# A change to a kernel

A Trainium2 kernel in raw Bass. Each change is traced through the code before it is run; then its result is given, and at the end why.

## The inputs

From the reference program:

~~~python
D_MODEL = 1024
BATCH = 1
SEQ = 256
DEPTH = 1
DEC_BATCH = 8
DEC_SEQ = 1
PAST_LEN = 2048
PAGE_SIZE = 128
EPS = 1e-6
GDN_HEADS = 8
GDN_DK = 128
GDN_DV = 128
CONV_W = 4
GDN_CHUNK = 64
MLA_HEADS = 8
Q_LORA = 512
KV_LORA = 512
NOPE_DIM = 128
ROPE_DIM = 64
V_DIM = 128
ROPE_THETA = 10000.0
Q_BLOCK = 128
MLA_SCALE = (NOPE_DIM + ROPE_DIM) ** -0.5
D_FF = 4 * D_MODEL
QKV_WIDTH = GDN_HEADS * (2 * GDN_DK + GDN_DV)
Z_WIDTH = GDN_HEADS * GDN_DV
LATENT_WIDTH = KV_LORA + ROPE_DIM
GATE_WIDTH = 2 * D_MODEL
OFF_Z = QKV_WIDTH
OFF_BETA = OFF_Z + Z_WIDTH
OFF_DECAY = OFF_BETA + GDN_HEADS
OFF_QDOWN = OFF_DECAY + GDN_HEADS
OFF_KVDOWN = OFF_QDOWN + Q_LORA
OFF_GATES = OFF_KVDOWN + LATENT_WIDTH
IN_WIDTH = OFF_GATES + GATE_WIDTH
IN_SPLITS = (OFF_Z, OFF_BETA, OFF_DECAY, OFF_QDOWN, OFF_KVDOWN, OFF_GATES)
kernel_name = 'hybrid_gdn_mla_gated_decoder_step'
~~~

The reference program's inputs, by name, type and shape:

~~~text
x_prompt: float32 [1, 256, 1024]
x_sample: float32 [8, 1, 1024]
cache_mla: float32 [1, 160, 128, 576]
state_gdn: float32 [1, 8, 8, 128, 128]
state_conv: float32 [1, 8, 3, 3072]
page_table: int32 [8, 16]
norm_mix: float32 [1, 1024]
w_in: float32 [1, 1024, 7248]
conv_w: float32 [1, 4, 3072]
a_log: float32 [1, 8]
dt_bias: float32 [1, 8]
gdn_norm: float32 [1, 128]
q_a_norm: float32 [1, 512]
w_uq: float32 [1, 512, 1536]
kv_a_norm: float32 [1, 512]
w_uk: float32 [1, 512, 1024]
w_uv: float32 [1, 512, 1024]
q_norm_nope: float32 [1, 128]
q_norm_rope: float32 [1, 64]
k_norm_nope: float32 [1, 128]
k_norm_rope: float32 [1, 64]
w_ya: float32 [1, 1024, 1024]
w_yb: float32 [1, 1024, 1024]
w_o: float32 [1, 1024, 1024]
norm_mlp: float32 [1, 1024]
w_up: float32 [1, 1024, 4096]
w_down: float32 [1, 4096, 1024]
~~~

## The kernel

This version passes the check below. Parts that the changes do not touch are left out, as marked.

~~~python
from contextlib import ExitStack
import numpy as np
import concourse.bass as bass
from concourse import mybir
F32 = mybir.dt.float32
F32R = mybir.dt.float32r
I32 = mybir.dt.int32
U16 = mybir.dt.uint16
ALU = mybir.AluOpType
ACT = mybir.ActivationFunctionType
AX = mybir.AxisListType.X
RMAX = bass.bass_isa.ReduceOp.max
P = 128
D = 1024
TP = 256
NS = 8
T = TP + NS
KC = D // P
H = 8
# ... lines 20 to 22 left out
ROPE = 64
# ... lines 24 to 26 left out
PAGES = PAST // PAGE
NT = NS * PAGES
NG = NT // 4
RING = 12
# ... lines 31 to 37 left out
CH = 128
# ... lines 39 to 45 left out
C_ID, C_BD, C_ROT, C_ONE = _col(P), _col(P), _col(P), _col(P)
# ... lines 47 to 99 left out
HP = H // 2
# ... lines 101 to 108 left out
PAIR_B = ["cs", "rwA", "rwB", "vt", "kt", "krow", "urow"]
# ... lines 110 to 113 left out
FRONT_B = [f"row{k}" for k in range(6)] + [f"pt{h}" for h in range(H)]
SIDE_A = FRONT_A + ["bg"] + [f"{n}_{b}" for b in range(HP) for n in PAIR_A]
SIDE_B = FRONT_B + [f"{n}_{b}" for b in range(HP) for n in PAIR_B]
# ... lines 117 to 119 left out
def a_count(name):
    return SIDE_A.index(name) + 1
# ... lines 122 to 131 left out
def build(nc, I, O):
    C_in, ctx = I["consts"], ExitStack()
    with ctx:
        sems = {}
        def S(name):
            if name not in sems:
                sems[name] = ctx.enter_context(nc.semaphore(name))
            return sems[name]
        taken = {}
        def place(name, shape, dt, off):
            off = (off + 31) // 32 * 32
            n = int(np.prod(shape[1:])) * 4
            taken[name] = (off, off + n)
            with ExitStack() as scope:
                if off:
                    scope.enter_context(nc.sbuf_tensor(f"below_{name}", [P, off // 4], F32))
                buffer = scope.enter_context(nc.sbuf_tensor(name, shape, dt))
            return buffer, off + n
# ... lines 150 to 156 left out
        decay_raw, o = place("decay_raw", [64, T], F32, o)
        cnew, o = place("cnew", [P, 4, NS], F32, o)
        snew, o = place("snew", [P, 64], F32, o)
# ... lines 160 to 173 stand in the diff
        wl, o = place("wl", [P, 2, 4, 512], F32R, o)
        kv, o = place("kv", [P, 4, T], F32, o)
        ch, o = place("ch", [P, 4, T], F32R, o)
# ... lines 177 to 181 left out
        vtok, _ = place("vtok", [P, 2, D], F32, QH)
        sq, o = place("sq", [P, 9, T], F32, o)
        XN = o
        xn, _ = place("xn", [P, KC, T], F32, o)
        qn, o = place("qn", [P, KC, T], F32, o)
        kn, o = place("kn", [P, KC, T], F32, o)
        qr, o = place("qr", [P, 4, T], F32, o)
        wmisc, _ = place("wmisc", [P, KC, 192], F32, taken["kn"][0])
        xtok, _ = place("xtok", [P, 3, D], F32, taken["ukh"][0])
        prow, _ = place("prow", [P, P], F32, taken["ukl"][0])
        assert o <= 212800, o
        w2h, _ = place("w2h", [P, 4, 512], F32R, QH)
        w2l, e = place("w2l", [P, 4, 512], F32R, taken["yb"][0])
        assert e <= PERSIST
        warm, _ = place("warm", [P, 640], F32, taken["qr"][0])
# ... lines 197 to 205 left out
        xeps, _ = place("xeps", [P, T], F32, taken["ukT67"][0])
# ... lines 207 to 210 left out
        qr64, o = place("qr64", [P, 4, NS], F32, o)
# ... lines 212 to 245 left out
        crope, o = place("crope", [P, RING, ROPE], F32, o)
        cTr, o = place("cTr", [P, 4, 512], F32, o)
        cTh, o = place("cTh", [P, 2, 4, P], F32R, o)
        cTl, o = place("cTl", [P, 2, 4, P], F32R, o)
        wuvf, e = place("wuvf", [P, 4, D], F32, taken["cTr"][0])
        assert e == o
        rpT, o = place("rpT", [P, 2 * P], F32, o)
        ksq, o = place("ksq", [P, 512], F32, o)
# ... lines 254 to 256 left out
        kss, o = place("kss", [P, 2, 4, H], F32, o)
        rk, o = place("rk", [P, 2, 4, H], F32, o)
        ssc, o = place("ssc", [P, 2, 4, H], F32, o)
# ... lines 260 to 272 stand in the diff
        TOP = 212800
        assert o <= taken["ukT01"][0], o
        oT, o = place("oT", [P, H, T], F32, WTS)
# ... lines 276 to 278 left out
        rwl, _ = place("rwl", [64, T], F32R, o)
# ... lines 280 to 292 left out
        lrh, _ = place("lrh", [P, T], F32R, o)
# ... lines 294 to 296 left out
        lsq, _ = place("lsq", [P, 4, T], F32, EARLY)
        scrow, _ = place("scrow", [24, 6, P], F32, e)
# ... lines 299 to 309 left out
        Xc, _ = place("Xc", [P, 4, 32], F32, taken["X_"][0])
        rhs_, _ = place("rhs_", [P, 2, CH], F32, taken["X_"][0])
        osq, _ = place("osq", [P, 2, T], F32, EARLY)
# ... lines 313 to 332 left out
        xsq, _ = place("xsq", [P, KC, T], F32, ATT)
        x2n, _ = place("x2n", [P, KC, T], F32, taken["mT"][0])
# ... lines 335 to 340 left out
        ps = ctx.enter_context(nc.psum_tensor("ps", [P, 8, 512], F32))
# ... lines 342 to 355 left out
        for g in range(2):
            front.append([(slice(0, 4), wuv[:, :, 512 * g:512 * g + 512])])
# ... lines 358 to 361 left out
        QP = BY_ACT.count(False)
# ... lines 363 to 375 left out
        SLOT = {0: 0, 1: 1, 3: 0, 6: 1, 7: 0, 8: 1, 9: 0, 10: 1}
        def hi_of(n):
# ... lines 378 to 390 stand in the diff
            return 8 * (j // 2) + 2 * b + j % 2
        def wait(eng, name, value):
            if not isinstance(value, int) or value > 0:
                eng.wait_ge(S(name), value)
        block = ctx.enter_context(nc.Block())
        @block.sync
        def _(sp):
            sp.dma_start(xtok[:, 0:2, :], I["x_prompt"][0].rearrange("(t p) n -> p t n", p=P)).then_inc(S("x_landed"), 16)
            sp.dma_start(xtok[0:NS, 2, :], I["x_sample"].rearrange("b s n -> (b s) n")).then_inc(S("x_landed"), 16)
            for n, parts in enumerate(front):
                if n == 4:
                    sp.wait_ge(S("pool_clear"), 1)
# ... lines 403 to 427 left out
            def page(u, n):
# ... lines 429 to 431 left out
                sp.dma_start(crope[:, u, :], rows_[:, LAT:LW]).then_inc(S(f"page_landed{u}"), 16)
            def turn(n):
                sp.wait_ge(S("planes_ready"), n - 1)
                wait(sp, "ct_raw", n - 1)
# ... lines 436 to 453 left out
            def pair_loads(b, k):
# ... lines 455 to 468 left out
                if k == 43:
                    sp.wait_ge(S("a_read"), a_count(f"out3_{b}"))
                    for s_ in range(NS):
                        sp.dma_start(O["gdn_sample"][0, s_, 2 * b:2 * b + 2].rearrange("h k v -> k h v"), sst[:, s_]).then_inc(S("gdn_out"), 16)
# ... lines 473 to 482 left out
            def front_loads(i):
                if i == 2:
                    sp.wait_ge(S("qrs_ready"), 1)
                    sp.dma_start(qr64[0:64, :, :], qr[64:128, :, TP:T]).then_inc(S("qr64_landed"), 16)
                    sp.dma_start(qr64[64:128, :, :], qr[0:64, :, TP:T]).then_inc(S("qr64_landed"), 16)
                if i == F_NOPE + 6:
                    sp.wait_ge(S("b_read"), b_count("row5"))
# ... lines 490 to 492 left out
                if i == F_END - 1:
                    sp.wait_ge(S("rows_out"), 48)
                    sp.wait_ge(S("a_read"), a_count(f"pv{H - 1}"))
# ... lines 496 to 501 left out
            for i in range(2 * NT):
                n = (i - 3) // 2 + RING - 8
                if i % 8 == 3 and i >= 16 and n < NT:
# ... lines 505 to 507 left out
                if i % 2 == 0 and i // 2 + 2 < NT:
# ... lines 509 to 513 left out
                if i == B_START + HP * B_SLOTS + 1:
                    z_load(0)
                    z_load(1)
# ... lines 517 to 524 stand in the diff
            def load(ns, r, src):
                sp.wait_ge(S("w_hi"), ns - 3 + 4 * r)
                sp.wait_ge(S("w_lo"), ns - 3 + 4 * r)
# ... lines 528 to 545 left out
            def y_out(t, half_):
                cols = slice(512 * half_, 512 * half_ + 512)
                dst = O["y_prompt"][0, P * t:P * t + P, cols] if t < 2 else O["y_sample"].rearrange("b s n -> (b s) n")[:, cols]
                sp.dma_start(dst, ytok[0:P if t < 2 else NS, t, cols]).then_inc(S("y_out"), 16)
# ... lines 550 to 565 left out
        def _(g):
            nc.gpsimd.memset(wmisc[:], 0.0).then_inc(S("pool_clear"), 1)
            pool_links = [0]
            def chunk_sum(k, c0, n):
                g.wait_ge(S("sq_ready"), k)
                while n > 1:
                    n //= 2
                    i = nc.gpsimd.tensor_tensor(sq[:, c0:c0 + n, :], sq[:, c0:c0 + n, :], sq[:, c0 + n:c0 + 2 * n, :], ALU.add)
# ... lines 574 to 576 left out
                        g.wait_ge(S("pool_link"), pool_links[0])
                i.then_inc(S("sq_summed"), 1)
            chunk_sum(1, 0, KC)
# ... lines 580 to 586 stand in the diff
            g.wait_ge(S("pool_clear"), 4)
            def group(gg, y):
                g.wait_ge(S("ms_ready"), gg + 1)
                nc.gpsimd.tensor_tensor(rk[:, y], kss[:, y], mhalf[:], ALU.pow).then_inc(S("rk_ready"), 1)
                g.wait_ge(S("s_ready"), gg + 1)
                nc.gpsimd.tensor_tensor(gate[:], mhalf[0:1, 0, 0:1], mhalf[0:1, 0, 0:1], ALU.add)
                nc.gpsimd.partition_all_reduce(smax[:].rearrange("p t h -> p (t h)"), ssc[:, y].rearrange("p t h -> p (t h)"), P, RMAX).then_inc(S("smax_ready"), 1)
            for gg in range(NG):
                group(gg, gg % 2)
        @block.scalar
        def _(act):
# ... lines 598 to 609 left out
            def hi(n):
# ... lines 611 to 614 left out
                nc.scalar.activation(hi_of(n), wraw[:, n % 4], ACT.Copy).then_inc(S("w_hi"), 1)
            def square(out, src, sem):
                nc.scalar.activation(out, src, ACT.Square).then_inc(S(sem), 1)
            def sqrt(rows_, w):
                act.wait_ge(S("side_read"), w)
                nc.scalar.activation(rsq[0:rows_, 1], rsq[0:rows_, 0], ACT.Sqrt).then_inc(S("sqrt_done"), 1)
            def drain(n, j, q, dst):
                act.wait_ge(S("chunk_done"), 4 * n + j + 1)
                nc.scalar.activation(dst, ps[:, q % 4, 0:T], ACT.Copy).then_inc(S("acc_act"), 1)
            def weigh_banks(n, q0, x, c0, col):
                for j in range(4):
# ... lines 626 to 630 left out
                    nc.scalar.activation(x[:, j, :], b_, ACT.Copy, scale=par[:, col + j:col + j + 1]).then_inc(S("acc_act"), 1)
# ... lines 632 to 657 left out
            nc.scalar.activation(ch[:], kv[:], ACT.Copy).then_inc(S("left_hi"), 1)
# ... lines 659 to 670 left out
            nc.scalar.activation(qdh[:], qd[:], ACT.Copy).then_inc(S("left_hi"), 1)
# ... lines 672 to 674 left out
            nc.scalar.activation(rsq[:, 1], rsq[:, 0], ACT.Sqrt).then_inc(S("sqrt_done"), 1)
# ... lines 676 to 678 left out
            for j in range(3):
                drain(6, j, 16 + j, qr[:, j, :])
            sqrt(P, side("kr_sum"))
            drain(6, 3, 19, qr[:, 3, :])
# ... lines 683 to 685 left out
            square(sq[:, 0:4, :], qr[:], "sq_ready")
# ... lines 687 to 697 left out
            for h in range(0, H, 2):
                act.wait_ge(S("ukT_done"), h + 1)
                nc.scalar.activation(ukT[h], ps[:, 4 + h % 4, :], ACT.Copy).then_inc(S("ukT_act"), 1)
            def turned_page(n):
                if n < 2:
                    act.wait_ge(S("tr_done"), n + 1)
# ... lines 704 to 732 stand in the diff
                wait(act, "lall_done", gg - 1)
                if gg % 4:
                    wait(act, "acc_done", gg - 1)
                    nc.scalar.activation(alpha[:, gg % 2], dm[:, gg % 2], ACT.Exp)
                nc.scalar.activation(pst[:, gg % 2, :, 0:8], ssc[:, gg % 2], ACT.Exp).then_inc(S("pst_ready"), 1)
            def pair_high(jj):
                act.wait_ge(S(f"bw_landed{jj % 2}"), 16 * (jj // 2 + 1))
                if jj >= 1:
                    act.wait_ge(S("a_done"), a_count(f"p{(jj - 1) % 6}_{(jj - 1) // 6}"))
                nc.scalar.activation(bwh[:], braw[:, jj % 2], ACT.Copy).then_inc(S("bw_hi"), 1)
            def decay_steps(i):
                if i == 0:
                    act.wait_ge(S("rows_out"), 48)
                    act.wait_ge(S("a_read"), a_count(f"pv{H - 1}"))
# ... lines 747 to 761 left out
            def front_act(i):
                if F_NOPE <= i < F_NOPE + 6:
                    k = i - F_NOPE
                    rows_, c0, n_ = P if k < 4 else NS, LAT * (k % 2), LAT if k % 2 == 0 else ROPE
                    nc.scalar.activation(ltok[k // 2][0:rows_, c0:c0 + n_], rows_out(f"row{k}")[0:rows_, 0:n_], ACT.Copy).then_inc(S("b_read"), 1)
                h = i - F_ATT
                if 0 <= h < H:
# ... lines 769 to 772 left out
                    nc.scalar.activation(pr[:, h % 3, 128:384], sc[:, h % 2, 128:384], ACT.Exp, bias=mx[:, h, 1:2], accum_out=ls[:, h, 1:2]).then_inc(S("exp_done"), 1)
                if 1 <= h < H + 1:
# ... lines 775 to 777 left out
                    nc.scalar.activation(pr[:, g_ % 3, 128:384], pr[:, g_ % 3, 128:384], ACT.Copy, scale=ls[:, g_, 1:2]).then_inc(S("p_ready"), 1)
# ... lines 779 to 783 left out
            def pair_act(b, k):
# ... lines 785 to 810 left out
                if k == 16:
# ... lines 812 to 814 left out
                    i.then_inc(S("b_read"), 1)
                if k == 20:
# ... lines 817 to 820 left out
                    i.then_inc(S("b_read"), 1)
                if k == 25:
                    bank = rows_out(f"krow_{b}")
                    nc.scalar.activation(kst[:], bank[0:96, 0:P], ACT.Copy)
                    nc.scalar.activation(kraw[32:64], bank[32:64, 0:P], ACT.Copy).then_inc(S("b_read"), 1)
                if k == 27:
                    bank = rows_out(f"urow_{b}")
                    nc.scalar.activation(ust[:], bank[0:96, 0:P], ACT.Copy)
                    nc.scalar.activation(kraw[64:96], bank[64:96, 0:P], ACT.Copy).then_inc(S("b_read"), 1)
                if k == 40:
                    act.wait_ge(S("sample_ready"), 4 * b + 4)
                    act.wait_ge(S("a_read"), a_count(f"o1_{b}"))
                    nc.scalar.activation(osq[:], oT[:, 2 * b:2 * b + 2, :], ACT.Square).then_inc(S("pair_sq"), 1)
                if k == 43:
                    act.wait_ge(S("a_read"), a_count(f"osr_{b}"))
                    nc.scalar.activation(lr[0:64, 1], lr[0:64, 0], ACT.Sqrt).then_inc(S("row_sqrt"), 1)
            def z_high(i):
# ... lines 838 to 841 left out
                nc.scalar.activation(wh2[:, ns % 2], wraw2[:, i % 2], ACT.Copy).then_inc(S("w_hi"), 1)
            def beside(i):
# ... lines 844 to 850 left out
                elif i == 2 * NT - 8:
                    z_high(0)
                elif i == 2 * NT - 6:
                    z_high(1)
            turned_page(0)
            for n in range(NT):
                g, t = n // 4, n % 4
                if n + 1 < NT:
# ... lines 859 to 872 stand in the diff
            act.wait_ge(S("closing"), 1)
            nc.scalar.activation(wall[:], wall[:], ACT.Exp).then_inc(S("wall_ready"), 1)
            nc.scalar.activation(mfin[:, 2], mfin[:, 1], ACT.Exp).then_inc(S("wall_ready"), 1)
# ... lines 876 to 882 left out
            nc.scalar.activation(prows[:, 0:256], ps[:, 6, 0:256], ACT.Copy).then_inc(S("yb_rows"), 1)
# ... lines 884 to 886 left out
            nc.scalar.activation(Bh[:], oT[:], ACT.Copy).then_inc(S("ya_hi"), 1)
# ... lines 888 to 891 left out
            def hi_at(ns, r):
                act.wait_ge(S(f"w_landed{(ns - NM) % 4}"), landed_later(ns, r))
                act.wait_ge(S("chunk_done"), 4 * (ns - 1) + 16 * r)
                nc.scalar.activation(wh2[:, ns % 2], wraw2[:, (ns - NM) % 4], ACT.Copy).then_inc(S("w_hi"), 1)
# ... lines 896 to 898 left out
            nc.scalar.activation(Ah[:], yb[:], ACT.Copy).then_inc(S("yb_hi"), 1)
# ... lines 900 to 911 left out
            nc.scalar.activation(xsq[:], xT[:], ACT.Square).then_inc(S("xsq_ready"), 1)
            hi_at(NM + 2, 3)
            act.wait_ge(S("c_read"), c_count("x2_sum"))
            nc.scalar.activation(rsq[:, 1], rsq[:, 0], ACT.Sqrt).then_inc(S("sqrt_done"), 1)
# ... lines 916 to 933 left out
        def _(v):
# ... lines 935 to 1011 left out
            V.tensor_tensor(cl[:], kv[:], ch[:].bitcast(F32), ALU.subtract).then_inc(S("left_lo"), 1)
# ... lines 1013 to 1017 left out
            V.tensor_tensor(qd[:], qd[:], rsq[:, 1].unsqueeze(1).to_broadcast([P, 4, T]), ALU.mult).then_inc(S("scaled"), 1)
            lo(6)
            v.wait_ge(S("left_hi"), 4)
            V.tensor_tensor(qdl[:], qd[:], qdh[:].bitcast(F32), ALU.subtract).then_inc(S("left_lo"), 1)
            V.tensor_copy(rsq[:, 0], rx[:]).then_inc(S("x_made"), 1)
# ... lines 1023 to 1027 left out
            V.scalar_tensor_tensor(krT[:], krT[:], par[:, PR_KR:PR_KR + 1], rsq[:, 1], ALU.mult, ALU.mult).then_inc(S("kr_ready"), 1)
# ... lines 1029 to 1032 left out
            V.tensor_tensor(rsq[:, 0], ps[:, 4 + (side("kr_rot") - 1) % 4, 0:T], consts[:, C_SIN], ALU.mult).then_inc(S("side_read"), 1)
            link(V.tensor_tensor(krT[:], krT[:], consts[:, C_COS], ALU.mult))
            v.wait_ge(S("side_read"), side("kr_rot"))
            V.tensor_tensor(krT[:], krT[:], rsq[:, 0], ALU.add).then_inc(S("kr_ready"), 1)
# ... lines 1037 to 1054 left out
            v.wait_ge(S("pool_clear"), 4)
            def split_planes(n):
                v.wait_ge(S(f"page_landed{n % RING}"), 32 * (n // RING) + 32)
                wait(v, "tr_landed", 16 * (n - 2))
# ... lines 1059 to 1076 stand in the diff
                m = mall[:, gg:gg + 1, :].rearrange("p o h -> p (o h)")
                r = V.tensor_reduce(m, smax[:].rearrange("p t h -> p h t"), AX, ALU.max)
                if gg % 4:
# ... lines 1080 to 1084 left out
                if gg % 4:
                    V.tensor_tensor(dm[:, y], last, m, ALU.subtract)
                V.tensor_tensor(ssc[:, y], ssc[:, y], mall[:, gg:gg + 1, :].to_broadcast([P, 4, H]), ALU.subtract).then_inc(S("sub_ready"), 1)
            def probabilities(gg):
                v.wait_ge(S("pst_ready"), gg + 1)
                V.tensor_reduce(lall[:, gg:gg + 1, :].rearrange("p o h -> p (o h)"), pst[:, gg % 2, :, 0:8].rearrange("p t h -> p h t"), AX, ALU.add).then_inc(S("lall_done"), 1)
            def accumulate(gg):
                if gg % 4:
                    link(V.tensor_tensor(asel[:, 1:1 + H], alpha[:, gg % 2], consts[:, C_HEADS], ALU.mult))
                    link(V.tensor_reduce(asel[:, 0:1], asel[:, 1:1 + H], AX, ALU.add))
                    v.wait_ge(S("pv_used"), gg + 1)
                    V.scalar_tensor_tensor(lacc[:], lacc[:], asel[:, 0:1], sum_bank(gg), ALU.mult, ALU.add).then_inc(S("acc_done"), 1)
                else:
                    v.wait_ge(S("pv_used"), gg + 1)
                    wait(v, "pvt_done", gg // 4)
                    V.tensor_copy(lacc[:], sum_bank(gg)).then_inc(S("acc_done"), 1)
                v.wait_ge(S("acc_done"), gg + 1)
            def latent_sum(s_):
                v.wait_ge(S("pvt_done"), s_ + 1)
                V.tensor_reduce(accT[:, s_:s_ + 1, :, :].rearrange("p o c h -> p (o c) h"), latent_bank(s_).rearrange("p c (t n) -> p c n t", t=4)[:, :, 0:8, :], AX, ALU.add).then_inc(S("accT_ready"), 1)
            def pair_low(jj):
                v.wait_ge(S("bw_hi"), jj + 1)
                if jj >= 1:
                    v.wait_ge(S("a_done"), a_count(f"p{(jj - 1) % 6}_{(jj - 1) // 6}"))
                V.tensor_tensor(bwl[:], braw[:, jj % 2], bwh[:].bitcast(F32), ALU.subtract).then_inc(S("bw_lo"), 1)
            def a_bank(name):
                v.wait_ge(S("a_done"), a_count(name))
                return ps[:, B_PAIR + SIDE_A.index(name) % 2]
# ... lines 1113 to 1118 left out
            def front_dve(i):
                if i == 0:
                    p_ = a_bank("ns")
                    for x, g, c0, n_ in ((qn, PR_QN, 0, H), (kn, PR_KN, 64, H), (qr, PR_QR, 128, 4)):
                        j = V.scalar_tensor_tensor(sample_heads(x), sample_heads(x), par[:, g:g + 1], p_[:, c0:c0 + n_ * NS].rearrange("p (h s) -> p h s", s=NS), ALU.mult, ALU.mult)
                    j.then_inc(S("a_read"), 1)
                    v.wait_ge(S("a_read"), a_count("ns"))
                    V.tensor_scalar(qg[:], sample_heads(qn), par[:, PR_KN:PR_KN + 1], None, ALU.mult).then_inc(S("qg_ready"), 1)
                if i == 1:
                    tmp = rtmp[:, 0, 0:4 * NS].rearrange("p (a s) -> p a s", s=NS)
                    V.tensor_tensor(tmp, a_bank("rots")[:, 0:4 * NS].rearrange("p (a s) -> p a s", s=NS), spread(C_SIN, 4), ALU.mult).then_inc(S("a_read"), 1)
                    link(V.tensor_tensor(sample_heads(qr), sample_heads(qr), spread(C_COS, 4), ALU.mult))
                    v.wait_ge(S("a_read"), a_count("rots"))
                    V.tensor_tensor(sample_heads(qr), sample_heads(qr), tmp, ALU.add).then_inc(S("qrs_ready"), 1)
                if i == 2:
                    for g in range(2):
                        V.tensor_copy(qrow[:, g], a_bank(f"qrow{g}")).then_inc(S("a_read"), 1)
                if i in (3, 5):
                    for p in (i - 3, i - 2):
                        V.scalar_tensor_tensor(qr[:, p, 0:TP], qr[:, p, 0:TP], par[:, PR_QR:PR_QR + 1], a_bank(f"rope{p}")[:, 0:TP], ALU.mult, ALU.mult).then_inc(S("a_read"), 1)
# ... lines 1139 to 1152 stand in the diff
                    link(V.tensor_tensor(qr[:, p, 0:TP], qr[:, p, 0:TP], consts[:, C_COS.start:C_COS.start + TP], ALU.mult))
                    v.wait_ge(S("a_read"), a_count(f"rot{p}"))
                    V.tensor_tensor(qr[:, p, 0:TP], qr[:, p, 0:TP], rtmp[:, p % 2, 0:TP], ALU.add).then_inc(S("qr_ready"), 1)
                if i == 8:
                    V.tensor_tensor(qk[:, 0], sample_heads(qn), sample_heads(kn), ALU.mult)
                    link(V.memset(qk[:, 1], 0.0))
                    for b in range(2):
                        r = slice(64 * b, 64 * b + 64)
                        j = V.tensor_tensor(qk[r, 1].rearrange("p (a b) s -> p a b s", b=2)[:, :, b, :], qr[r, :, TP:T],
                                            krT[r, TP:T].unsqueeze(1).to_broadcast([64, 4, NS]), ALU.mult)
                    j.then_inc(S("qk_ready"), 1)
                if i == 9:
                    V.tensor_copy(idr[:], consts[:, C_ID])
                    split(nrow[:, 0:TP], nrowh[:], nrowl[:], "nope_split")
                    V.tensor_copy(snew[:], a_bank("snew")[:, 0:64]).then_inc(S("a_read"), 1)
                if F_NOPE <= i < F_NOPE + H:
                    for x, g, n_ in ((qn, PR_QN, 0), (kn, PR_KN, H)):
                        t = x[:, i - F_NOPE, 0:TP]
                        V.scalar_tensor_tensor(t, t, par[:, g:g + 1], a_bank(f"nope{n_ + i - F_NOPE}")[:, 0:TP], ALU.mult, ALU.mult).then_inc(S("a_read"), 1)
                h = i - F_ATT
                if 0 <= h < H:
                    p_ = a_bank(f"sc{h}")
                    if h >= 2:
                        v.wait_ge(S("exp_done"), h - 1)
                    V.tensor_tensor(sc[:, h % 2, :], p_[:, 0:384], consts[:, C_NEG], ALU.add).then_inc(S("a_read"), 1)
                    v.wait_ge(S("a_read"), a_count(f"sc{h}"))
# ... lines 1179 to 1184 left out
                if h >= 3:
                    V.tensor_copy(yb[:, h - 3, 0:TP], a_bank(f"pv{h - 3}")[:, 0:TP]).then_inc(S("a_read"), 1)
            def decay_steps(i):
# ... lines 1188 to 1195 left out
                if i == 2:
# ... lines 1197 to 1200 left out
                    for n in range(2):
                        s_ = slice(CH * n, CH * n + CH)
# ... lines 1203 to 1255 left out
            def pair_dve(b, k):
# ... lines 1257 to 1261 left out
                        V.tensor_tensor(qkv[:, j, :], bank(f"p{j}")[:, 0:T], rx[:], ALU.mult).then_inc(S("a_read"), 1)
# ... lines 1263 to 1272 left out
                    V.tensor_copy(eg[:, hh, :], bank(f"gr{hh}")[:, 0:T]).then_inc(S("a_read"), 1)
# ... lines 1274 to 1291 left out
                    V.tensor_copy(small(7)[:, :, hh], p_[:, TP:T]).then_inc(S("a_read"), 1)
# ... lines 1293 to 1297 left out
                        V.tensor_tensor(qkv[:, c, :], qkv[:, c, :], bank(f"lb{c}")[:, 0:T], ALU.mult).then_inc(S("a_read"), 1)
# ... lines 1299 to 1331 left out
                if 22 <= k < 30 and k % 2 == 0:
                    s_ = (k - 22) // 2 + 1
                    V.tensor_tensor(Xc[:], blocks(bank(f"x{s_}")[:, 0:128]), level_mask(C_LVL[s_]), ALU.mult).then_inc(S("a_read"), 1)
                if 22 <= k < 30 and k % 2 == 1:
                    s_ = (k - 22) // 2 + 1
                    V.tensor_tensor(Tc[:], Tc[:], blocks(bank(f"t{s_}")[:, 0:128]), ALU.subtract).then_inc(S("a_read"), 1)
# ... lines 1338 to 1342 left out
                    V.tensor_copy(Xc[96:128], p_[96:128]).then_inc(S("a_read"), 1)
# ... lines 1344 to 1355 left out
                    V.tensor_scalar(U_[64:96, :, 96:128], blocks(p_[64:96, 128:256]), -1.0, None, ALU.mult).then_inc(S("a_read"), 1)
# ... lines 1357 to 1367 left out
                    V.tensor_tensor(sm[:, 4].rearrange("p (j a h) -> p a h j", a=2, h=2), kq[:, :, :, :, 0], egs, ALU.mult).then_inc(S("a_read"), 1)
# ... lines 1369 to 1382 left out
                def state_out(m):
                    p_ = bank(f"out{m}")
                    v.wait_ge(S("sst_landed"), 16 * NS * (b + 1))
                    for w in range(4):
                        s_, hh = 2 * m + w // 2, w % 2
# ... lines 1388 to 1413 left out
                if k == 38:
# ... lines 1415 to 1418 left out
                    V.tensor_tensor(st[:], st[:], two("s1"), ALU.add).then_inc(S("a_read"), 1)
# ... lines 1420 to 1423 left out
                if k == 42:
                    V.tensor_scalar(lr[0:64, 0], bank("osr")[0:64, 0:T], 1.0 / P, EPS, ALU.mult, ALU.add).then_inc(S("a_read"), 1)
# ... lines 1426 to 1429 left out
                        V.scalar_tensor_tensor(oT[:, 2 * b + hh, :], oT[:, 2 * b + hh, :], par[:, PR_GDN:PR_GDN + 1], bank(f"ob{hh}")[:, 0:T], ALU.mult, ALU.mult).then_inc(S("a_read"), 1)
            def z_low(i):
# ... lines 1432 to 1435 left out
                V.tensor_tensor(zl[:, i % 2], wraw2[:, i % 2], wh2[:, ns % 2].bitcast(F32), ALU.subtract).then_inc(S("w_lo"), 1)
# ... lines 1437 to 1440 left out
            def beside(i):
# ... lines 1442 to 1448 left out
                elif i == 2 * NT - 7:
                    z_low(0)
                elif i == 2 * NT - 5:
# ... lines 1452 to 1454 left out
            for n in range(NT):
                g, t = n // 4, n % 4
# ... lines 1457 to 1464 stand in the diff
                    probabilities(g - 2)
# ... lines 1466 to 1480 stand in the diff
                V.tensor_tensor(wl2[:, ns % 2], wraw2[:, (ns - NM) % 4], wh2[:, ns % 2].bitcast(F32), ALU.subtract).then_inc(S("w_lo"), 1)
            scaled(NG - 1)
            probabilities(NG - 2)
            z_low(2)
            z_out(0)
            accumulate(NG - 2)
            maxima(NG - 1)
            sn = snew[:].rearrange("p (h s) -> p s h", s=NS)
            v.wait_ge(S("mall_ready"), NG)
            link(V.tensor_reduce(mfin[:, 0], mall[:].rearrange("p (s g) h -> p s h g", g=4), AX, ALU.max))
            link(V.tensor_tensor(mfin[:, 0], mfin[:, 0], sn, ALU.max))
            V.tensor_tensor(wall[:].rearrange("p (s g) h -> p s g h", g=4), mall[:].rearrange("p (s g) h -> p s g h", g=4),
                            mfin[:, 0].unsqueeze(2).to_broadcast([P, NS, 4, H]), ALU.subtract)
            V.tensor_tensor(mfin[:, 1], sn, mfin[:, 0], ALU.subtract).then_inc(S("closing"), 1)
            z_low(3)
            probabilities(NG - 1)
            v.wait_ge(S("lall_done"), NG)
            v.wait_ge(S("wall_ready"), 2)
            link(V.tensor_tensor(lall[:], lall[:], wall[:], ALU.mult))
            V.tensor_reduce(lfin[:, 0], lall[:].rearrange("p (s g) h -> p s h g", g=4), AX, ALU.add).then_inc(S("closing"), 1)
            z_low(4)
            accumulate(NG - 1)
# ... lines 1503 to 1525 left out
            V.tensor_tensor(Bl[:], oT[:], Bh[:].bitcast(F32), ALU.subtract).then_inc(S("ya_ready"), 1)
# ... lines 1527 to 1627 left out
        def _(pe):
            mm = nc.tensor.matmul
            ident = consts[:, C_ID]
# ... lines 1631 to 1750 left out
            for h in range(H):
                if h >= 4:
                    pe.wait_ge(S("ukT_act" if h % 2 == 0 else "ukT_dve"), (h - 4) // 2 + 1)
                for c in range(4):
                    i = nc.tensor.transpose(ps[:, 4 + h % 4, 128 * c:128 * c + 128], ukf[c][:, 128 * h:128 * h + 128], ident)
                i.then_inc(S("ukT_done"), 1)
            pe.wait_ge(S("acc_read"), QP)
            def transposes(n):
                pe.wait_ge(S(f"page_landed{n}"), 32)
                wait(pe, "ct_raw", n)
# ... lines 1761 to 1805 stand in the diff
                    k = mm(sum_bank(gg)[32 * t:32 * t + 32], pst[:, gg % 2, t, :], clat[:, (4 * gg + t) % RING, :], start=True, stop=True)
                k.then_inc(S("pv_used"), 1)
            def latent_columns(s_):
                pe.wait_ge(S("acc_done"), 4 * s_ + 4)
                for c in range(4):
                    k = nc.tensor.transpose(latent_bank(s_)[:, c, :], lacc[:, P * c:P * c + P], ident)
                k.then_inc(S("pvt_done"), 1)
            def begin_a(name):
# ... lines 1814 to 1816 left out
                return ps[:, B_PAIR + k % 2]
            def begin_b(name):
                wait(pe, "b_read", SIDE_B.index(name))
                return ps[:, B_ROWS]
# ... lines 1821 to 1828 left out
            def pair_pe(b, k):
# ... lines 1830 to 1836 left out
                def read(name):
                    pe.wait_ge(S("a_read"), a_count(f"{name}_{b}"))
# ... lines 1839 to 1906 left out
                if 22 <= k < 30 and k % 2 == 0:
                    s_ = (k - 22) // 2 + 1
# ... lines 1909 to 1918 left out
                if 22 <= k < 30 and k % 2 == 1:
                    s_ = (k - 22) // 2 + 1
# ... lines 1921 to 2000 left out
            def front_pe(i):
# ... lines 2002 to 2063 left out
                if 0 <= h < H:
                    pe.wait_ge(S("qr_ready"), 4)
                    pe.wait_ge(S("a_read"), a_count(f"nope{H + h}"))
# ... lines 2067 to 2072 left out
                if 2 <= h < H + 2:
                    pe.wait_ge(S("p_ready"), h - 1)
                    p_ = begin_b(f"pt{h - 2}")
                    for j in range(3):
                        k = nc.tensor.transpose(p_[:, 128 * j:128 * j + 128], pr[:, (h - 2) % 3, 128 * j:128 * j + 128], ident)
                    b_done(k)
                if h >= 3:
                    g_ = h - 3
                    pe.wait_ge(S("b_read"), b_count(f"pt{g_}"))
                    p_, hd = begin_a(f"pv{g_}"), slice(128 * g_, 128 * g_ + 128)
# ... lines 2083 to 2085 left out
            def beside(i):
# ... lines 2087 to 2089 left out
                if i == B_START - 1:
# ... lines 2091 to 2093 left out
                    for n in range(2):
                        j = nc.tensor.transpose(p_[:, 64 * n:64 * n + 64], rw[:, CH * n:CH * n + CH], ident[0:64, 0:64])
                    a_done(j)
                if b is not None:
                    pair_pe(b, k)
            transposes(0)
# ... lines 2100 to 2130 stand in the diff
                    for kc in range(4):
                        w_hi, w_lo = wh2[:, ns % 2, kc, 128 * j:128 * j + 128], zl[:, i % 2, kc, 128 * j:128 * j + 128]
                        mm(out, w_hi, mh[:, kc, :], start=i % 2 == 0 and kc == 0, stop=False)
# ... lines 2134 to 2239 left out
    I = {n: nc.dram_tensor(n, a.shape, mybir.dt.from_np(a.dtype), kind="ExternalInput").ap() for n, a in arrays.items()}
# ... lines 2241 to 2244 left out
~~~

## The check

Each version is built for the chip and then run in the instruction-level simulator with its race detector on. The run must end, and the outputs must be finite and agree with the reference within bounds. A version can fail by a data race, a semaphore race, a deadlock, NaN or inf, wrong values, a read of memory that it has not written, or a refusal by the build. The simulator fills memory that was never written with NaN and refuses most reads of bytes that still belong to an earlier tile.

## Change 1, to the kernel above

~~~diff
--- before.py
+++ after.py
@@ -160,14 +160,16 @@
         ab, o = place("ab", [64, 4], F32, o)
         ptab, o = place("ptab", [1, NS * PAGES], I32, o)
         rsq, o = place("rsq", [P, 3, T], F32, o)
-        qeff, e = place("qeff", [P, NS, 5, 16], F32, taken["rsq"][0])
+        qeff, e = place("qeff", [P, NS, 4, H], F32, taken["rsq"][0])
+        qrope, e = place("qrope", [P, NS, 2 * H], F32, e)
+        qeffh, e = place("qeffh", [P, NS, 4, H], F32R, e)
         idr, e = place("idr", [P, P], F32R, e)
         assert e <= taken["rsq"][1]
         rx, o = place("rx", [P, T], F32, o)
         yb, o = place("yb", [P, KC, T], F32, o)
         PERSIST = o
-        ukh, o = place("ukh", [P, 4, D], F32R, o)
-        ukl, o = place("ukl", [P, 4, D], F32R, o)
+        ukh, o = place("ukh", [P, 4, D + H], F32R, o)
+        ukl, o = place("ukl", [P, 4, D + H], F32R, o)
         ATT = o
         wraw, o = place("wraw", [P, 4, 4, 512], F32, o)
         wh, o = place("wh", [P, 2, 4, 512], F32R, o)
@@ -260,13 +262,14 @@
         smax, o = place("smax", [P, 4, H], F32, o)
         mhalf, o = place("mhalf", [P, 4, H], F32, o)
         prows, o = place("prows", [P, 512], F32, o)
-        sparts, o = place("sparts", [P, 2, 4, 2, H], F32, o)
+        sparts, o = place("sparts", [P, 2, 4, H], F32, o)
         lacc, o = place("lacc", [P, 512], F32, o)
         accT, o = place("accT", [P, NS, 4, H], F32, o)
         dm, o = place("dm", [P, 2, H], F32, o)
         alpha, o = place("alpha", [P, 2, H], F32, o)
         asel, o = place("asel", [P, 1 + H], F32, o)
         gate, o = place("gate", [1, 1], F32, o)
+        qeffl, _ = place("qeffl", [P, NS, 4, H], F32R, taken["prows"][0])
         olat, _ = place("olat", [P, NS, 4, H], F32, taken["prows"][0])
         onew, _ = place("onew", [P, NS, 4, H], F32, taken["rpT"][0])
         oseq, _ = place("oseq", [P, 4, H, NS], F32, taken["onew"][0])
@@ -378,13 +381,15 @@
             return ukh[:, :, (n - UK) * 512:(n - UK + 1) * 512] if n in (UK, UK + 1) else w2h[:] if n == 2 else wh[:, SLOT[n]]
         def lo_of(n):
             return ukl[:, :, (n - UK) * 512:(n - UK + 1) * 512] if n in (UK, UK + 1) else w2l[:] if n == 2 else wl[:, SLOT[n]]
-        B_TR, B_SCORE, B_PAIR, B_ROWS = 3, 4, 5, 7
+        B_TR, B_ROPE, B_PAIR, B_ROWS = 3, 4, 5, 7
+        KG = [(slice(0, 384), 0, 3, False), (slice(384, 768), 3, 3, False), (slice(768, 1024), 6, 2, True)]
         trp = ps[:, B_TR, :].rearrange("p (c n) -> p c n", c=4)
-        stp = ps[:, B_SCORE, :].rearrange("p (t n) -> p t n", t=4)
         def sum_bank(gg):
-            return ps[:, 3 if gg < NG - 2 else 4, :]
+            return ps[:, B_TR if gg < NG - 2 else B_ROWS, :]
         def latent_bank(s_):
             return sum_bank(4 * s_ + 3).rearrange("p (c n) -> p c n", c=4)
+        def rope_scores_of(gg):
+            return ps[:, B_ROPE, 256 + 32 * (gg % 2):288 + 32 * (gg % 2)].rearrange("p (t h) -> p t h", h=H)
         def tokens(n):
             return slice(P * (n % 4), P * (n % 4) + P)
         def chunk_column(b, j):
@@ -517,8 +522,7 @@
                 if i == 2 * NT - 3:
                     z_load(2)
                     z_load(3)
-            sp.wait_ge(S("half_done"), 2 * NT)
-            sp.wait_ge(S("qk_done"), NG)
+            sp.wait_ge(S("group_done"), 3 * NT)
             sp.dma_start(wuvf[:], wuv).then_inc(S("wuvf_landed"), 16)
             for i in range(4, NZ):
                 z_load(i)
@@ -580,7 +584,7 @@
             chunk_sum(2, 4, 4)
             chunk_sum(4, 0, 4)
             g.wait_ge(S("heads_spread"), 1)
-            nc.gpsimd.memset(qeff[:], 0.0).then_inc(S("pool_clear"), 1)
+            nc.gpsimd.memset(qrope[:], 0.0).then_inc(S("pool_clear"), 1)
             g.wait_ge(S("chunk_done"), 4 * NF)
             nc.gpsimd.memset(pst[:], 0.0).then_inc(S("pool_clear"), 1)
             nc.gpsimd.memset(mhalf[:], -0.5).then_inc(S("pool_clear"), 1)
@@ -704,29 +708,28 @@
                     nc.scalar.activation(cTr[:, :, tokens(n)], trp, ACT.Copy).then_inc(S("ct_raw"), 1)
                 else:
                     act.wait_ge(S("tr_landed"), 16 * (n - 1))
-                    if n % 4 == 0:
-                        wait(act, "qk_done", n // 4)
+                    if n == 4:
+                        act.wait_ge(S("first_scores"), 1)
                     nc.scalar.activation(cTr[:, :, tokens(n)].bitcast(U16).rearrange("p c (t x) -> p x c t", x=2), turned[:, n % 2].bitcast(U16).rearrange("p (x c t) -> p x c t", x=2, c=4), ACT.Copy).then_inc(S("ct_raw"), 1)
                 act.wait_ge(S("ct_raw"), n + 1)
-                wait(act, "half_done", 2 * (n - 1))
+                wait(act, "group_done", 3 * (n - 1))
                 nc.scalar.activation(cTh[:, n % 2], cTr[:, :, tokens(n)], ACT.Copy).then_inc(S("ct_hi"), 1)
-            def squares(n, half_):
-                k = 2 * n + half_
-                act.wait_ge(S("half_done"), k + 1)
-                if half_ == 0 and n % 4 == 0:
+            def squares(n, j):
+                k, (_, h0, count, scored) = 3 * n + j, KG[j]
+                act.wait_ge(S("group_done"), k + 1)
+                if j == 0 and n % 4 == 0:
                     wait(act, "rk_ready", n // 4 - 1)
+                    wait(act, "s_half", n // 4 - 1)
                 wait(act, "ksq_ready", k)
-                for h in range(4):
-                    i = nc.scalar.activation(ksq[:, P * h:P * h + P], ps[:, k % 3, P * h:P * h + P], ACT.Square, accum_out=kss[:, n // 4 % 2, n % 4, 4 * half_ + h:4 * half_ + h + 1])
+                if scored and n >= 4:
+                    nc.scalar.activation(sparts[:, n // 4 % 2, n % 4, :], ps[:, k % 3, P * count:P * count + H], ACT.Copy)
+                for h in range(count):
+                    i = nc.scalar.activation(ksq[:, P * h:P * h + P], ps[:, k % 3, P * h:P * h + P], ACT.Square, accum_out=kss[:, n // 4 % 2, n % 4, h0 + h:h0 + h + 1])
                 i.then_inc(S("ksq_ready"), 1)
             def turned_rope(gg):
                 act.wait_ge(S("rope_done"), gg + 1)
-                wait(act, "qk_done", gg)
-                nc.scalar.activation(rpT[:], ps[:, B_SCORE, 0:2 * P], ACT.Copy).then_inc(S("rope_ready"), 1)
-            def score_rows(gg):
-                act.wait_ge(S("qk_done"), gg + 1)
-                wait(act, "st_done", gg)
-                nc.scalar.activation(prows[:], ps[:, B_SCORE, :], ACT.Copy).then_inc(S("ssb_ready"), 1)
+                wait(act, "rope_scored", gg)
+                nc.scalar.activation(rpT[:], ps[:, B_ROPE, 0:2 * P], ACT.Copy).then_inc(S("rope_ready"), 1)
             def exps(gg):
                 act.wait_ge(S("sub_ready"), gg + 1)
                 wait(act, "pv_used", gg - 1)
@@ -859,14 +862,13 @@
                     turned_page(n + 1)
                 if t == 2:
                     turned_rope(g)
-                if t == 3:
-                    score_rows(g)
                 beside(2 * n)
                 squares(n, 0)
                 if t == 3 and g >= 1:
                     exps(g - 1)
                 beside(2 * n + 1)
                 squares(n, 1)
+                squares(n, 2)
             z_high(2)
             z_high(3)
             exps(NG - 1)
@@ -1059,18 +1061,24 @@
                 V.tensor_copy(planes[:].bitcast(U16).rearrange("p (x l) -> p x l", x=2), clat[:, n % RING, :].bitcast(U16).rearrange("p (l x) -> p x l", x=2)).then_inc(S("planes_ready"), 1)
             def split_lo(n):
                 v.wait_ge(S("ct_hi"), n + 1)
-                wait(v, "half_done", 2 * (n - 1))
+                wait(v, "group_done", 3 * (n - 1))
                 V.tensor_tensor(cTl[:, n % 2], cTr[:, :, tokens(n)], cTh[:, n % 2].bitcast(F32), ALU.subtract).then_inc(S("ct_lo"), 1)
-            def score_parts(gg):
-                v.wait_ge(S("st_done"), gg + 1)
-                V.tensor_reduce(sparts[:, gg % 2].rearrange("p t a h -> p t (a h)"), stp.rearrange("p t (c n) -> p t n c", c=4)[:, :, 0:16, :], AX, ALU.add).then_inc(S("s_parts"), 1)
+            def first_parts():
+                v.wait_ge(S("first_scores"), 1)
+                V.tensor_copy(sparts[:, 0], ps[:, B_ROPE, 384:416].rearrange("p (t h) -> p t h", h=H)).then_inc(S("first_parts"), 1)
+            def query_slot(s_):
+                wait(v, "group_done", 48 * s_)
+                V.tensor_copy(ukh[:, :, D:D + H], qeffh[:, s_])
+                V.tensor_copy(ukl[:, :, D:D + H], qeffl[:, s_]).then_inc(S("slot_ready"), 1)
             def scaled(gg):
                 y = gg % 2
-                v.wait_ge(S("s_parts"), gg + 1)
+                if gg == 0:
+                    v.wait_ge(S("first_parts"), 1)
                 v.wait_ge(S("rk_ready"), gg + 1)
-                V.tensor_tensor(ssc[:, y], sparts[:, y, :, 0, :], rk[:, y], ALU.mult).then_inc(S("s_half"), 1)
+                V.tensor_tensor(ssc[:, y], sparts[:, y], rk[:, y], ALU.mult).then_inc(S("s_half"), 1)
                 v.wait_ge(S("s_half"), gg + 1)
-                V.tensor_tensor(ssc[:, y], sparts[:, y, :, 1, :], ssc[:, y], ALU.add).then_inc(S("s_ready"), 1)
+                v.wait_ge(S("rope_scored"), gg + 1)
+                V.tensor_tensor(ssc[:, y], rope_scores_of(gg), ssc[:, y], ALU.add).then_inc(S("s_ready"), 1)
             def maxima(gg):
                 y = gg % 2
                 v.wait_ge(S("smax_ready"), gg + 1)
@@ -1139,14 +1147,20 @@
                 if i == 4:
                     v.wait_ge(S("pool_clear"), 2)
                     for g in range(2):
-                        V.tensor_copy(qeff[:, :, 0:4, 4 * g:4 * g + 4], a_bank(f"qcol{g}").rearrange("p (c q x) -> p x c q", c=4, q=4)[:, 0:NS]).then_inc(S("a_read"), 1)
-                    qx = qeff[:, :, 4, 8:16].rearrange("p s (a b) -> p a b s", b=2)
+                        V.tensor_copy(qeff[:, :, :, 4 * g:4 * g + 4], a_bank(f"qcol{g}").rearrange("p (c q x) -> p x c q", c=4, q=4)[:, 0:NS]).then_inc(S("a_read"), 1)
+                    qx = qrope[:].rearrange("p s (j a b) -> p j a b s", j=2, b=2)
                     v.wait_ge(S("qrs_ready"), 1)
-                    V.tensor_copy(qx[0:64, :, 0, :], qr[0:64, :, TP:T])
-                    V.tensor_copy(qx[64:128, :, 1, :], qr[64:128, :, TP:T])
+                    V.tensor_copy(qx[0:64, 0, :, 0, :], qr[0:64, :, TP:T])
+                    V.tensor_copy(qx[64:128, 1, :, 1, :], qr[64:128, :, TP:T])
                     v.wait_ge(S("qr64_landed"), 32)
-                    V.tensor_copy(qx[0:64, :, 1, :], qr64[0:64])
-                    V.tensor_copy(qx[64:128, :, 0, :], qr64[64:128]).then_inc(S("qeff_ready"), 1)
+                    V.tensor_copy(qx[0:64, 0, :, 1, :], qr64[0:64])
+                    V.tensor_copy(qx[64:128, 1, :, 0, :], qr64[64:128])
+                    v.wait_ge(S("a_read"), a_count("qcol1"))
+                    V.tensor_copy(qeffh[:], qeff[:]).then_inc(S("qeff_ready"), 1)
+                    v.wait_ge(S("qeff_ready"), 1)
+                    V.tensor_tensor(qeffl[:], qeff[:], qeffh[:].bitcast(F32), ALU.subtract).then_inc(S("qeff_split"), 1)
+                    v.wait_ge(S("qeff_split"), 1)
+                    query_slot(0)
                 if 6 <= i < 10:
                     p = i - 6
                     V.tensor_tensor(rtmp[:, p % 2, 0:TP], a_bank(f"rot{p}")[:, 0:TP], consts[:, C_SIN.start:C_SIN.start + TP], ALU.mult).then_inc(S("a_read"), 1)
@@ -1457,8 +1471,10 @@
                 beside(2 * n)
                 if n + 1 < NT:
                     split_lo(n + 1)
-                if t == 0 and g >= 1:
-                    score_parts(g - 1)
+                if n and n % 16 == 0:
+                    query_slot(n // 16)
+                if n == 4:
+                    first_parts()
                 if t == 1 and g >= 1:
                     scaled(g - 1)
                 if t == 1 and g >= 2:
@@ -1466,15 +1482,13 @@
                     accumulate(g - 2)
                 if t == 3 and g >= 1:
                     maxima(g - 1)
-                if n == NT - 1:
-                    score_parts(g)
                 beside(2 * n + 1)
                 if n + 3 < NT:
                     split_planes(n + 3)
                 if t == 2 and g >= 2 and g % 4 == 1:
                     latent_sum(g // 4 - 1)
                 if t == 3:
-                    v.wait_ge(S("ksq_ready"), 2 * n + 2)
+                    v.wait_ge(S("ksq_ready"), 3 * n + 3)
                     V.tensor_scalar(kss[:, g % 2], kss[:, g % 2], 1.0 / 128, EPS, ALU.mult, ALU.add).then_inc(S("ms_ready"), 1)
             def lo_at(ns, r):
                 v.wait_ge(S("w_hi"), ns + 1 + 4 * r)
@@ -1761,45 +1775,48 @@
                 for c in range(4):
                     k = nc.tensor.transpose(trp[:, c, :], clat[:, n % RING, P * c:P * c + P], ident)
                 k.then_inc(S("tr_done"), 1)
-            def keys(n, half_):
-                k, cols = 2 * n + half_, slice(512 * half_, 512 * half_ + 512)
-                out = ps[:, k % 3, :]
-                pe.wait_ge(S("ct_lo"), n + 1)
-                wait(pe, "ksq_ready", k - 2)
-                for c in range(4):
+            def key_chunks(n, j, chunks):
+                k, (cols, _, count, scored) = 3 * n + j, KG[j]
+                if scored and n >= 4:
+                    cols = slice(cols.start, cols.stop + H)
+                    pe.wait_ge(S("slot_ready"), n // 16 + 1)
+                out = ps[:, k % 3, 0:cols.stop - cols.start]
+                if chunks[0] == 0:
+                    pe.wait_ge(S("ct_lo"), n + 1)
+                    wait(pe, "ksq_ready", k - 2)
+                for c in chunks:
                     mm(out, cTh[:, n % 2, c], ukh[:, c, cols], start=c == 0, stop=False)
                     mm(out, cTh[:, n % 2, c], ukl[:, c, cols], start=False, stop=False)
                     i = mm(out, cTl[:, n % 2, c], ukh[:, c, cols], start=False, stop=c == 3)
-                i.then_inc(S("half_done"), 1)
+                if chunks[-1] == 3:
+                    i.then_inc(S("group_done"), 1)
             def rope_columns(gg):
                 for u in range(4 * gg, 4 * gg + 4):
                     pe.wait_ge(S(f"page_landed{u % RING}"), 32 * (u // RING) + 32)
-                wait(pe, "s_parts", gg)
+                wait(pe, "rope_ready", gg)
                 for m in range(2):
                     u = (4 * gg + 2 * m) % RING
-                    k = nc.tensor.transpose(ps[:, B_SCORE, P * m:P * m + P], crope[:, u:u + 2, :].rearrange("p u n -> p (u n)"), ident)
+                    k = nc.tensor.transpose(ps[:, B_ROPE, P * m:P * m + P], crope[:, u:u + 2, :].rearrange("p u n -> p (u n)"), ident)
                 k.then_inc(S("rope_done"), 1)
-            def query_products(gg):
-                s = gg // 4
-                pe.wait_ge(S("ct_raw"), 4 * gg + 4)
+            def rope_scores(gg):
                 pe.wait_ge(S("rope_ready"), gg + 1)
                 pe.wait_ge(S("qeff_ready"), 1)
-                wait(pe, "s_parts", gg)
-                for c in range(4):
-                    mm(ps[32 * c:32 * c + 16, B_SCORE, :], qeff[:, s, c, :], cTr[:, c, :], start=True, stop=False)
+                wait(pe, "s_ready", gg - 1)
+                for m in range(2):
+                    out = rope_scores_of(gg)[:, 2 * m:2 * m + 2, :].rearrange("p t h -> p (t h)")
+                    k = mm(out, rpT[:, P * m:P * m + P], qrope[:, gg // 4, :], start=True, stop=True)
+                k.then_inc(S("rope_scored"), 1)
+            def first_scores():
+                pe.wait_ge(S("ct_raw"), 4)
+                pe.wait_ge(S("qeff_ready"), 1)
                 for t in range(4):
-                    r = slice(64 * (t % 2), 64 * (t % 2) + 64)
-                    k = mm(ps[32 * t:32 * t + 16, B_SCORE, P * t:P * t + P], qeff[r, s, 4, :], rpT[r, P * (t // 2):P * (t // 2) + P], start=False, stop=True)
-                k.then_inc(S("qk_done"), 1)
-            def score_columns(gg):
-                pe.wait_ge(S("ssb_ready"), gg + 1)
-                for t in range(4):
-                    k = nc.tensor.transpose(stp[:, t, :], prows[:, P * t:P * t + P], ident)
-                k.then_inc(S("st_done"), 1)
+                    for c in range(4):
+                        k = mm(ps[:, B_ROPE, 384 + H * t:384 + H * t + H], cTr[:, c, tokens(t)], qeff[:, 0, c, :], start=c == 0, stop=c == 3)
+                k.then_inc(S("first_scores"), 1)
             def weigh(gg):
                 pe.wait_ge(S("pst_ready"), gg + 1)
                 if gg >= NG - 2:
-                    pe.wait_ge(S("s_parts"), NG)
+                    pe.wait_ge(S("b_read"), len(SIDE_B))
                 wait(pe, "acc_done", gg)
                 wait(pe, "accT_ready", gg // 4)
                 for t in range(4):
@@ -2100,31 +2117,31 @@
             for n in range(NT):
                 g, t = n // 4, n % 4
                 if t == 3:
-                    query_products(g)
+                    rope_scores(g)
+                if n == 3:
+                    first_scores()
                 if n == 0:
                     transposes(1)
-                if t == 0 and g >= 1:
-                    score_columns(g - 1)
                 if t == 1 and g >= 2:
                     weigh(g - 2)
                 if t == 2:
                     rope_columns(g)
                 beside(2 * n)
-                keys(n, 0)
+                key_chunks(n, 0, (0, 1, 2, 3))
+                key_chunks(n, 1, (0,))
                 if t == 2 and g >= 2 and g % 4 == 1:
                     latent_columns(g // 4 - 1)
-                if n == NT - 1:
-                    score_columns(g)
                 beside(2 * n + 1)
-                keys(n, 1)
+                key_chunks(n, 1, (1, 2, 3))
+                key_chunks(n, 2, (0, 1, 2, 3))
             def z_unit(i, mh, ml):
                 ns = NP + i
                 pe.wait_ge(S("w_lo"), ns + 1)
-                for j in ((3, 1, 2, 0) if i == 0 else range(4)):
+                for j in ((3, 0, 1, 2) if i == 0 else range(4)):
                     if i == 0 and j == 3:
                         pe.wait_ge(S("acc_done"), NG - 2)
                     elif i == 0:
-                        pe.wait_ge(S("ksq_ready"), max(k + 1 for k in range(2 * NT) if k % 3 == j))
+                        pe.wait_ge(S("ksq_ready"), 3 * (NT - 1) + j + 1)
                     if i >= 2 and i % 2 == 0:
                         pe.wait_ge(S("acc_read"), QP + 4 * (i // 2 - 1) + j + 1)
                     out = ps[:, j, 0:T]
~~~

### Trace

1. The hunks in order.
 - `qeff` shrinks; `qrope` and `qeffh` join it inside `rsq`; `ukh` and `ukl` gain H columns.
 - `sparts` halves; `qeffl` overlays `prows`.
 - Bank 4 becomes `B_ROPE`; late sums move from bank 4 to bank 7; key groups become 384, 384 and 256 wide.
 - SP waits on `group_done`; Pool clears `qrope`.
 - ACT: `squares` takes three groups and copies scores into `sparts`; `score_rows` goes.
 - DVE: `first_parts` and `query_slot` are added, `scaled` is changed, and the i == 4 front step is rewritten.
 - PE: `key_chunks`, `rope_scores` and `first_scores` replace `keys`, `query_products` and `score_columns`; `weigh` and `z_unit` get new waits.

2. Space. In `rsq`: 1024 + 512 + 1024 + 512 = 3072 bytes, under 3·264·4 = 3168. `ukh` and `ukl` grow by 128 bytes each; `sparts` falls from 512 to 256. `qeffl` takes 1024 of the 2048 bytes of `prows`. The full totals depend on omitted lines.

3. Is every byte of `qeff` written, now that its memset is gone? For g = 0 and 1, `qeff[:, :, :, 4 * g:4 * g + 4]` covers heads 0–3 and 4–7, all four chunks and all eight samples. Yes. `qrope` is cleared as the second `pool_clear` step, and i == 4 waits for 2; that memset follows `heads_spread`, which also keeps the writes off live `rsq`.

4. Are the rope columns right? `rpT` rows 0–63 hold page u and rows 64–127 hold page u+1. Columns j = 0 are filled only on rows 0–63, j = 1 only on rows 64–127. Even heads come from `qr[0:64]` and `qr64[64:128]`, odd ones from `qr[64:128]` and `qr64[0:64]`, matching head 2a+b. One K=128 product therefore gives 16 correct columns for two pages, and `2 * m:2 * m + 2` places them.

5. The split queries. `qeffh` follows a wait on `a_count("qcol1")`, `qeffl` waits `qeff_ready`, and `query_slot(0)` waits `qeff_split`. `qeff_ready` rises on a DVE instruction queued behind the `qrope` copies; the Trainium skill page on PSUM calls the VectorE queue strict FIFO. `ukh` and `ukl` receive F32R outputs, so the matmul operands are produced in their own dtype.

6. Slot changes. For n = 16, `wait(v, "group_done", 48)` means pages 0–15 are finished; PE's third group at n = 16 needs `slot_ready` 2. DVE first passes `split_lo(17)`, needing `ct_hi` 18 and `group_done` 48, both reachable before that third group. At n = 48 the wait is 144 = 3·48. No cycle, and no overwrite while PE reads.

7. Key banks. Group k waits `ksq_ready` k−2, which says group k−3 in the same bank has been read. The score copy precedes the squares that carry the increment. Widths are 384, 384 and 264, inside a bank. Heads 0–2, 3–5 and 6–7 fill `kss`. Splitting group 1 around `beside` leaves its accumulation alone in its bank. The `z_unit` waits become 190, 191 and 192 with NT = 64, the last group of each bank.

8. `sparts` reuse. At page 4g ACT waits `s_half` g−1, so `scaled(g-2)` has read that half. DVE reads it after `rk_ready`, whose chain begins at `ksq_ready` 3n+3. Group 0 is filled by `first_parts` instead, at n = 4, before `scaled(0)` at n = 5.

9. Can `first_scores` deadlock? It waits `ct_raw` 4, which ACT gives at its n = 2, and `qeff_ready`. The earlier `query_products(0)` took the same `qeff_ready` wait at the same page. ACT's `turned_page(4)` waits `first_scores`, and PE reaches that before page 3's keys. The four column groups of bank 4 run one after another, so `start=True` clears only bits of finished groups. `cTr` is not overwritten before they end.

10. `rpT`: ACT rewrites it after `rope_scored` gg, so the previous products have read it. `rope_scores(gg)` waits `s_ready` gg−1, so `scaled(gg-2)` has left that 32-column half. Columns 0–255, 256–319 and 384–415 do not overlap.

11. Is bank 4 ordered as a bank? `rope_columns(gg)` at page 4gg+2 used to wait `s_parts` gg; now it waits `rope_ready` gg. DVE's `rope_scores_of(gg-1)` read occurs at its page 4gg+1, after `split_lo(4gg+2)`. The last `ct_lo` gate printed on PE is `ct_lo` 4gg+2, published one page earlier; `weigh(gg-2)` waits only `acc_done` gg−2. No printed wait directly orders that read against the transposes, or against ACT's `rpT` copy. The Trainium skill page on PSUM says accesses of two engines to one bank and quadrant collide even at different columns.

12. How close are they? DVE can start `scaled(gg-1)` once page 4gg's groups are done and its `beside` is through; `rk_ready` is normally old by then. PE still has all 36 matmuls of page 4gg+1 before the transposes. The bytes are disjoint and the usual schedule separates them by most of a page. The hazard at bank granularity stays possible; a byte conflict is absent. For `first_parts`, a full page or more separates it from `rope_columns(1)`, and the side steps on PE likely wait on later DVE reads; the lines are omitted.

13. Late sums in bank 7: `weigh` for the last two groups waits `b_read` equal to `len(SIDE_B)`, so ACT has drained every row bank. `latent_bank(3)` follows to bank 7. Closing uses of bank 7 are omitted. `z_unit` at j == 3 still waits `acc_done` NG−2, the last reader of bank 3.

14. Remaining removals. SP's `wuvf` load over `cTr`, `cTh` and `cTl` waits `group_done` 192; `first_scores` was long before. `qeffl` is last read at n = 48, ahead of `olat` in the closing. No printed line still waits on `half_done`, `qk_done` or `s_parts`.

15. Forecast: values, counts and waits agree on every printed path. The riskiest new access is the DVE score read in bank 4 beside PE's next rope transposes; columns are disjoint, their halves are protected by `s_ready`, and time separates them, but bank-wide ordering is not explicit. A pass is somewhat likelier, with a bank race the main alternative.

Verdict before the run: it passes the check (chance of passing: 60 in 100).

### Result

The version failed with a data race.

~~~text
PsumBankConflict: PSUM bank conflict (core 0): PE WRITE(ps) and the earlier DVE READ(ps) both use PSUM bank 4, partitions 0-31, and nothing orders them: the earlier instruction is DVE instruction #137 and engine PE is only synchronized with DVE instructions through #134.
Prior Instruction I-7359 : DVE TensorTensor wait:S[rope_scored]>=1 out=[dt.float32@ssc_set:[[64, 128], [1, 32]]] in=[dt.float32@ps_set+2304:[[4096, 128], [1, 32]], dt.float32@ssc_set:[[64, 128], [1, 32]]] op=AluOpType.add  update:S[s_ready]++1
Current Instruction I-11637 :  PE Matmult wait:S[rope_ready]>=1 out=[dt.float32@ps_set+2048:[[4096, 128], [1, 128]]] in=[dt.float32@consts_sb_set:[[1995, 128], [1, 128]], dt.float32@crope_set+256:[[768, 128], [1, 128]]] start_tensor_calc=True stop_tensor_calc=True is_transpose=True tile_size=(128, 128) tile_position=(0, 0) 
~~~

## Trying a fix

Step 11 found this: PE's transpose into bank 4 at ps+2048 waits only `rope_ready` 1, while DVE #137, the add of `scaled(0)` reading ps+2304 and raising `s_ready`, is beyond #134, the last DVE instruction PE is ordered behind. `rope_columns(gg)` has to wait `s_ready` gg.

~~~diff
--- before.py
+++ after.py
@@ -1794,5 +1794,5 @@
                 for u in range(4 * gg, 4 * gg + 4):
                     pe.wait_ge(S(f"page_landed{u % RING}"), 32 * (u // RING) + 32)
-                wait(pe, "rope_ready", gg)
+                wait(pe, "s_ready", gg)
                 for m in range(2):
                     u = (4 * gg + 2 * m) % RING
~~~

`s_ready` gg puts the read of `scaled(gg-1)` before the transposes, and through `rope_done` before ACT's `rpT` copy; `first_parts` is covered too. `rope_scores(gg-1)` has already waited `rope_ready` gg. `scaled(gg-1)` stands at DVE page 4gg+1 and needs printed PE work of earlier pages only, so no cycle shows. The remaining risk is a hidden fault in the omitted closing, around bank 7 after the last latent sums. Chance of passing: 80 in 100.

The patched version passed the check.

The run confirms that the `s_ready` gg wait orders bank 4 for this check; the patched version was not run on a chip. It cures the fault, since the reading add itself raises that semaphore. It gives up starting the transposes before that add ends. The `s_ready` gg−1 wait left in `rope_scores` is now implied and could go. The forecast's doubt about the closing rested on left-out lines; the run showed no fault there.

## Why change 1 failed

The deciding rule is the one in the check's message and on the Trainium skill page on PSUM: two engines on one bank and quadrant need ordering, even at disjoint columns. In the passing kernel `wait(pe, "s_parts", gg)` supplied it, because the reduce that read the bank raised `s_parts`. That page reports an error and wrong reads when such accesses overlap, so a run on a chip could go wrong; whether these two meet in time there was not tried.

The trace in hindsight. Step 11 found the pair and wrote "No printed wait directly orders that read against the transposes". Step 12 went wrong by setting this aside: "the usual schedule separates them by most of a page". Time was assumed to order two engines, although step 11 had itself cited the bank rule. Step 15 then preferred "columns are disjoint", the argument that step 10 had introduced. The removed `wait(pe, "s_parts", gg)` beside the added `rope_scores_of(gg)` read showed the missing edge.

Step 12 was also loose on `first_parts`, leaving it to omitted lines. PE's wait for `ct_lo` 6 does not close it, since `split_lo(5)` comes before `first_parts()` in DVE's page 4. The message does: DVE issues at least `split_planes(7)`, `split_lo(6)` and the multiply between that copy and #137, so the copy is #133 at the latest, and PE was synchronized through #134. In the patched version `s_ready` 1 orders it as well, because `scaled(0)` waits `first_parts`. Step 12's remark that `rk_ready` is "normally old by then" was not shown.

Step 10 checked `rope_scores(gg)` for bytes only. Its `s_ready` gg−1 wait does not order the bank 4 read of `scaled(gg-1)` before its matmuls. The patched wait in `rope_columns(gg)` comes first in PE's order and covers them too.

Step 11's "waits only `acc_done` gg−2" passes over `weigh`'s waits on `pst_ready` and `accT_ready`; both come from earlier pages and do not order the read. Steps 7, 13 and 14 count with NT = 64, which is wrong: NS is 8 and each sample has 2048 / 128 = 16 pages, so NT is 128 and NG is 32. The `z_unit` waits are 382, 383 and 384, SP waits for `group_done` 384, `qeffl` is last read at n = 112, and `latent_bank(7)` is the one that moves to bank 7. What those steps conclude from the order of the waits does not change.

To carry over. When a change puts an access into a PSUM bank that another engine also uses, check that the two engines' accesses to one bank and quadrant are ordered, whatever the columns and reads included. The order may come from a wait on the access's own semaphore or through a chain of other waits. Distance in the schedule and disjoint columns do not replace it.
